# A change to a kernel

A Trainium2 kernel in Tile. Each change is traced through the code before it is run; then its result is given, and at the end why.

## The inputs

From the reference program:

~~~python
D_MODEL = 1024
BATCH = 1
SEQ = 256
DEPTH = 2
CHUNK = 64
QBLOCK = 64
N_EVEN = (DEPTH + 1) // 2
N_ODD = DEPTH // 2
A_HEADS = 8
A_HEAD_DIM = 64
A_WIDTH = A_HEADS * A_HEAD_DIM
IDX_HEADS = 16
IDX_DIM = 64
TOPK_MAX = 256
REL_BUCKETS = 32
REL_MAX_DIST = 128
B_GROUPS = 8
B_GROUP_DIM = 64
B_WIDTH = B_GROUPS * B_GROUP_DIM
B_CHUNK = 128
C_HEADS = 8
C_KEY_DIM = 128
C_VAL_DIM = 128
C_WIDTH = C_HEADS * C_VAL_DIM
D_FF = 2816
CONV_WIDTH = 3
EPS = 1e-6
AB_SPLITS = (A_WIDTH, A_WIDTH, A_WIDTH, IDX_HEADS * IDX_DIM, IDX_DIM, IDX_HEADS, B_WIDTH, B_WIDTH)
AB_IN = sum(AB_SPLITS)
C_SPLITS = (C_HEADS * C_KEY_DIM, C_HEADS * C_KEY_DIM, C_WIDTH, C_WIDTH)
C_IN = sum(C_SPLITS)
F32 = jnp.float32
DEPTH_2 = 1
DELTA_HEAD_DIM = 128
DELTA_WIDTH = D_MODEL // 2
N_DELTA_HEADS = DELTA_WIDTH // DELTA_HEAD_DIM
SHORT_CONV = 5
POOL_WINDOWS = (2, 4, 8, 16)
N_POOL_GROUPS = len(POOL_WINDOWS)
POOL_WIDTH = D_MODEL - DELTA_WIDTH
POOL_GROUP_DIM = POOL_WIDTH // N_POOL_GROUPS
def setup_inputs(seed=0):
    out = dict(first_inputs(seed))
    for name, value in second_inputs(seed + 1).items():
        if name != "x":
            out[name + "_2"] = value
    return out
def setup_inputs(seed=0):
    import zlib
    import numpy as np
    out = dict(_drawn_inputs(seed))
    spreads = {}
    factors = {'ab_b_s': 4.099,
     'norm_mix_w_2': 3.061,
     'head_norm_w_2': 6.738,
     'pool_scale_2': 3.982,
     'norm_ffn_w_2': 4.169,
     'norm_final_w_2': 2.833}
    for name, (base, spread) in spreads.items():
        noise = np.random.default_rng([zlib.crc32(name.encode()), seed]).standard_normal(out[name].shape)
        drawn = base * np.exp(spread * noise) if base else spread * noise
        out[name] = __import__('jax').numpy.asarray(drawn.astype(out[name].dtype))
    for name, factor in factors.items():
        out[name] = (out[name] * factor).astype(out[name].dtype)
    return out
~~~

## The kernel

This version passes the check below. Parts that the changes do not touch are left out, as marked.

~~~python
from contextlib import ExitStack
import numpy as np
import concourse.bass as bass
import concourse.tile as tile
from concourse import mybir
F32 = mybir.dt.float32
F32R = mybir.dt.float32r
U8 = mybir.dt.uint8
AF = mybir.ActivationFunctionType
OP = mybir.AluOpType
AX = mybir.AxisListType
PSUM = bass.MemoryType.PSUM
DRAM = bass.MemoryType.DRAM
D = 1024
S = 256
# ... lines 16 to 20 left out
NE = 16
CAP = 32
# ... lines 23 to 51 left out
class Kernel:
    def __init__(self, ctx, tc, I, out, dbg=None, stop=99):
        self.tc, self.nc, self.I, self.out, self.dbg, self.stop = tc, tc.nc, I, out, dbg, stop
# ... lines 55 to 57 left out
        self.sm = tp(name="sm", bufs=2)
# ... lines 59 to 67 left out
    def acc(self):
        return self.psA.tile([128, 512], F32, name="acc")
    def mm(self):
        return self.psM.tile([128, 512], F32, name="mm")
# ... lines 72 to 77 left out
    def row_bc(self, src_row, n, parts=128):
        return bass.AP(tensor=src_row.tensor, offset=src_row.offset, ap=[[0, parts], [1, n]])
    def gains(self, more=1):
        I = self.I
        rows = (I["mix_norm"][0:1, :], I["ffn_norm"][0:1, :], I["mix_norm"][1:2, :], I["ffn_norm"][1:2, :],
                I["final_norm"].rearrange("(a b) -> a b", a=1), I["norm_mix_w_2"], I["norm_ffn_w_2"],
                I["norm_final_w_2"].rearrange("(a b) -> a b", a=1))
        while len(self.gain_rows) < min(self.gain_at + 1 + more, len(rows)):
            g = self.gain.tile([128, D], F32, name="gain")
            self.load(g, self.row_bc(rows[len(self.gain_rows)], D))
            self.gain_rows.append(g)
        self.gain_at += 1
        return self.gain_rows[self.gain_at - 1]
# ... lines 91 to 93 left out
        I, u = self.I, []
# ... lines 95 to 144 left out
    def prepare(self):
        b, k0, k1, c0, c1 = self.units[self.pos + len(self.ready)]
# ... lines 147 to 175 left out
        self.nc.vector.tensor_tensor(l, src, h.bitcast(F32), op=OP.subtract)
# ... lines 177 to 181 left out
    def formB(self, ps, x):
        wh, wl = self.take(8, 128)
        xh, xl = x
        mm = self.nc.tensor.matmul
# ... lines 186 to 197 left out
    def formA(self, ps, x, k0, first, last, final=False):
# ... lines 199 to 221 left out
    def transposes(self, parts, ident=None, bank=None):
        p = self.tp() if bank is None else bank
        for i, a in enumerate(parts):
            n, m = a.shape[0], a.shape[1]
            self.nc.tensor.transpose(p[:m, i * 128:i * 128 + n], a, (ident or self.ident)[:n, :n])
        return p
# ... lines 228 to 241 left out
    def squares(self, t, c, hs, junk, gain=None):
        nc, gp, sm = self.nc, self.nc.gpsimd, self.sm
        two = gain is not None
        m = [sm.tile([128, 1], F32, name=f"m{t}{i}", bufs=2) for i in range(1 + two)]
        if two:
            hg = self.half(t, c)
# ... lines 248 to 277 left out
    def normT(self, g, i=0, between=()):
        xn = [self.spl.tile([128, D], F32, name="xn", bufs=2) for _ in range(2)]
# ... lines 280 to 309 left out
        for n, (c, k0) in enumerate(segs):
# ... lines 311 to 341 left out
        nc, I, per = self.nc, self.I, self.per
# ... lines 343 to 352 left out
    def params(self, pool):
        nc, I, per = self.nc, self.I, self.per
# ... lines 355 to 371 left out
        self.rw = per.tile([128, 8, NE], F32, name="rw")
# ... lines 373 to 394 left out
        nc, I = self.nc, self.I
# ... lines 396 to 405 left out
    def lower_bounds(self):
        nc, sm, lb = self.nc, self.sm, self.lb
# ... lines 408 to 416 left out
        self.ca = ca = sm.tile([128, 2, 8], F32, name="ca", bufs=1)
        nc.vector.tensor_scalar(ca[:, 0], lb[:, 0], -0.5, 0.5, op0=OP.mult, op1=OP.add)
        nc.vector.tensor_tensor(ca[:, 1], lb[:, 0], ca[:, 0], op=OP.add)
    def mixer_ab(self):
        nc, I, sm = self.nc, self.I, self.sm
        with ExitStack() as st:
            sp = st.enter_context(self.tc.tile_pool(name="s1", bufs=1))
            wk = st.enter_context(self.tc.tile_pool(name="s1w", bufs=2))
            b8 = lambda: sp.tile([128, 8, S], F32, name="b8", bufs=4)
            g0 = self.gains(0)
            self.preload(5)
            relb = sm.tile([32, 8], F32, name="relb", bufs=1)
# ... lines 429 to 436 left out
            for t in range(2):
                for c in range(2):
                    self.squares(t, c, self.half(t, c), self.acc())
# ... lines 440 to 446 left out
            p = self.mm()
            self.formB(p[:, :S], x)
            bt = self.mm()
# ... lines 450 to 452 left out
            nc.scalar.copy(bs, bt[:8, :384])
# ... lines 454 to 459 left out
            nc.scalar.copy(kiw, p[:80, :S])
            tiw = sp.tile([128, 2, 16], F32, name="tiw")
            tik = sp.tile([128, 2, 64], F32, name="tik")
            ssk = sm.tile([128, 2], F32, name="ssk", bufs=1)
            dup = sp.tile([128, 2, 2, 64], F32, name="dup")
            ikT = sp.tile([128, S], F32, name="ikT")
            bias = b8()
            bsT = sm.tile([128, 8], F32, name="bsT", bufs=1)
            def index_keys():
# ... lines 469 to 472 left out
                for t in range(2):
                    nc.scalar.activation(dup[:, t, 0, :], tik[:, t, :], AF.Square, accum_out=ssk[:, t:t + 1])
# ... lines 475 to 479 left out
            def index_keys_turned():
                p = self.transposes([dup[:, t].rearrange("p d c -> p (d c)") for t in range(2)])
                nc.scalar.copy(ikT, p[:, :S])
            def bias_part(i):
                p = self.tp()
                nc.tensor.matmul(p, self.flip, brev[:, 2 * i:2 * i + 2, :], start=True, stop=True)
                nc.scalar.copy(bias[:, 2 * i:2 * i + 2, :], p.rearrange("p (a c) -> p a c", a=2))
            def spatial(i):
                if i < 2:
                    p = self.transposes([ws[:, 4 * i + j, :] for j in range(4)])
                    nc.scalar.copy(wsT[:, 4 * i:4 * i + 4, :], p.rearrange("p (a c) -> p a c", a=4))
# ... lines 491 to 494 left out
            def pairs(dst, scale=1.0):
                hold = []
                def step(m):
                    if m % 2 == 0:
                        hold.append(self.mm())
# ... lines 500 to 512 left out
            def scores(t, h0, per):
                W = 128 * (t + 1)
                pp = [self.tp(), self.tp()]
                for i in range(per):
                    for e in range(2):
                        h = h0 + 2 * i + e
                        r = slice(64 * e, 64 * e + 64)
                        nc.tensor.matmul(pp[e][:, i * W:(i + 1) * W], iqT[r, h // 2, t * 128:(t + 1) * 128], ikT[r, :W],
                                         start=True, stop=True)
                for e in range(2):
                    rl = wk.tile([128, 512], F32, name="rl")
# ... lines 524 to 533 left out
            def select(t, rounds):
                W = 128 * (t + 1)
                for i in rounds:
                    m8 = sm.tile([128, 8], F32, name="m8")
                    nc.vector.max(m8, score[t])
                    nc.vector.match_replace(score[t], m8, score[t], GONE)
                if rounds[-1] == 7:
                    nc.vector.tensor_scalar(score[t], score[t], GONE, NEG, op0=OP.not_equal, op1=OP.mult)
                    nc.gpsimd.tensor_tensor(bp[t], bias[:, :, S - W:], score[t][:, None, :].to_broadcast([128, 8, W]),
# ... lines 543 to 547 left out
            pr, pT, mx, den = {}, {}, {}, {}
            def logits(t, h0, per):
                W = 128 * (t + 1)
                if h0 == 0:
                    pr[t], mx[t] = b8(), sm.tile([128, 8], F32, name="mx")
                pp = [self.tp(), self.tp()]
                for i in range(per):
                    for e in range(2):
                        h = h0 + 2 * i + e
                        r = slice(64 * e, 64 * e + 64)
                        nc.tensor.matmul(pp[e][:, i * W:(i + 1) * W], qT[r, h // 2, t * 128:(t + 1) * 128],
                                         kT[r, h // 2, :W], start=True, stop=True)
                for e in range(2):
                    for i in range(per):
                        h = h0 + 2 * i + e
                        nc.vector.tensor_tensor_reduce(out=pr[t][:, h, :W], in0=pp[e][:, i * W:(i + 1) * W],
                                                       in1=bp[t][:, h, :], op0=OP.add, op1=OP.max, scale=1.0,
                                                       scalar=GONE, accum_out=mx[t][:, h:h + 1])
                if h0 + 2 * per == 8:
                    nc.vector.tensor_scalar(mx[t], mx[t], -1.0, None, op0=OP.mult)
                    den[t] = sm.tile([128, 8], F32, name="den")
            def expo(t, hs):
                W = 128 * (t + 1)
                for h in hs:
                    nc.scalar.activation(pr[t][:, h, :W], pr[t][:, h, :W], AF.Exp, bias=mx[t][:, h:h + 1],
                                         accum_out=den[t][:, h:h + 1])
            def share(t, q):
                W = 128 * (t + 1)
                a = slice(4 * q, 4 * q + 4)
                nc.vector.reciprocal(den[t][:, a], den[t][:, a])
                for h in range(4 * q, 4 * q + 4):
                    d = den[t][:, h:h + 1]
                    nc.vector.tensor_scalar(pr[t][:, h, :W], pr[t][:, h, :W], d, None, op0=OP.mult)
            def turn(t, q):
                if q == 0:
                    pT[t] = b8()
                for kt in range(t + 1):
                    p = self.transposes([pr[t][:, 4 * q + j, kt * 128:(kt + 1) * 128] for j in range(4)])
                    nc.scalar.copy(pT[t].rearrange("p h (k c) -> p k h c", k=2)[:, kt, 4 * q:4 * q + 4, :],
                                   p.rearrange("p (a c) -> p a c", a=4))
            def values(t):
                o = self.tp()
                for h in range(8):
                    r = slice(64 * (h % 2), 64 * (h % 2) + 64)
# ... lines 592 to 594 left out
                cs = slice(t * 128, (t + 1) * 128)
                self.split_x(ya[0][:, :, cs], ya[1][:, :, cs], o.rearrange("p (a c) -> p a c", a=4))
            def v_done(ps):
                for t in range(2):
                    nc.scalar.copy(vt[:, t, :], ps[t])
            gv = self.spl.tile([128, D], F32, name="xn", bufs=2).rearrange("p (t c) -> p t c", t=2)
            gu = self.spl.tile([128, D], F32, name="xn", bufs=2).rearrange("p (t c) -> p t c", t=2)
            def gv_done(ps):
                rr = []
                for t in range(2):
                    nc.scalar.activation(gv[:, t, :], ps[t], AF.Gelu_apprx_tanh)
                    ss = sm.tile([128, 1], F32, name="ss")
                    sqj = wk.tile([128, 512], F32, name="rl")
                    nc.scalar.activation(sqj, gv[:, t, :], AF.Square, accum_out=ss)
                    rr.append(self.rstd(ss, 1.0 / 512, 1))
# ... lines 610 to 615 left out
            def mix(q):
                p = self.mm()
# ... lines 618 to 621 left out
                mixed.append(p)
            def gate():
                both = sp.tile([128, 2, 4, 2 * 128], F32R, name="yb")
                yb.extend([both[:, 0], both[:, 1]])
                for t in range(2):
                    p = self.transposes([gu[:, t, j * 128:(j + 1) * 128] for j in range(4)])
                    cs = slice(t * 128, (t + 1) * 128)
# ... lines 629 to 637 left out
            held = []
            main = pairs(qT, 0.125) + pairs(kT) + self.formA_steps(x, v_done)
            main += self.formA_steps(x, held.append) + self.formA_steps(x, held.append)
            self.along(main, {
                0: ((scores, 1, 0, 2),), 1: ((scores, 1, 4, 2),), 2: ((scores, 1, 8, 2),), 3: ((scores, 1, 12, 2), (low, nc.gpsimd)),
                4: ((select, 1, (0, 1, 2, 3)),), 5: ((select, 1, (4, 5, 6, 7)), (scores, 0, 0, 4)), 6: ((scores, 0, 8, 4),),
                7: ((select, 0, (0, 1, 2, 3)),), 8: ((logits, 1, 0, 2), (select, 0, (4, 5))),
                9: ((logits, 1, 4, 2), (select, 0, (6, 7)), (low, nc.vector)), 10: ((expo, 1, range(4)), (logits, 0, 0, 4)),
# ... lines 646 to 648 left out
            gv_done(held[0])
            gu_done(held[1])
# ... lines 651 to 656 left out
    def ffn(self, l):
        nc, I, sm = self.nc, self.I, self.sm
        wu, wd = I["ffn_w_up"][l], I["ffn_w_down"][l]
        with ExitStack() as st:
            wk = st.enter_context(self.tc.tile_pool(name=f"fw{l}", bufs=3))
            g = self.gains()
            cw = self.cw[l]
            ps = [[self.acc() for _ in range(2)] for _ in range(2)]
# ... lines 665 to 669 left out
            def conv(p, yi, ch):
                nc.scalar.activation(yi, p, AF.Identity, scale=cw[:, 2, ch:ch + 1], bias=cw[:, 3, ch:ch + 1])
# ... lines 672 to 675 left out
            def low(yy):
                gh = wk.tile([128, S], F32R, name="gh")
                gl = wk.tile([128, S], F32R, name="gl")
                self.split_x(gh, gl, yy[:, 0, :])
                return gh, gl
            def down(j, gg):
                wh, wl = [a[:, 0, :].rearrange("p (c n) -> p c n", c=2) for a in self.take(1, D, j == NJ - 1)]
# ... lines 683 to 691 left out
            for j in range(NJ + 1):
                if j < NJ:
                    pa, pb = self.mm(), self.tp()
# ... lines 695 to 697 left out
                if j < NJ:
                    yy = wk.tile([128, 2, S], F32, name="yy")
# ... lines 700 to 710 left out
            gain = self.gains() if l else None
            for t in range(2):
                for c in range(2):
                    self.squares(t, c, ps[c][t], self.mm(), gain)
            self.sums = ps
        self.dump(f"h{2 + 2 * l}", self.h.rearrange("p a b -> p (a b)"))
    def mixer_c(self):
        nc, I, sm = self.nc, self.I, self.sm
        with ExitStack() as st:
            sp = st.enter_context(self.tc.tile_pool(name="s3", bufs=1))
            wk = st.enter_context(self.tc.tile_pool(name="s3w", bufs=2))
            g = self.gains()
            gco, rst = self.gco, self.crow[:, 64:64 + S]
            at = sp.tile([128, 8, 2, 128], F32, name="at")
# ... lines 725 to 727 left out
            for t in range(2):
                for c in range(2):
                    nc.scalar.copy(self.half(t, c), self.sums[c][t])
# ... lines 731 to 734 left out
            iv = sp.tile([128, 2, D], F32, name="iv")
            gt = sp.tile([128, 2, D], F32, name="gt")
            two = lambda p: p.rearrange("p (a c) -> p a c", a=2)
            def f_done(m, p):
                nc.scalar.activation(kk[:, m - 1:m + 1, :], two(p), AF.Tanh, scale=0.5)
                for mm in (m - 1, m):
                    nc.vector.tensor_scalar(kk[:, mm, :], kk[:, mm, :], ca[:, 0, mm:mm + 1], ca[:, 1, mm:mm + 1],
                                            op0=OP.mult, op1=OP.add)
            def q_done(m, p):
                th = wk.tile([128, 512], F32, name="X", bufs=6)
                nc.scalar.activation(th, p, AF.Tanh, scale=0.5)
                nc.vector.scalar_tensor_tensor(qq[:, m - 1:m + 1, :], two(th), 1.0, two(p), op0=OP.add, op1=OP.mult)
            def pairs(done):
                hold = []
                def step(m):
                    if m % 2 == 0:
                        hold.append(self.mm())
# ... lines 752 to 756 left out
            def i_done(c):
                def f(ps):
                    for t in range(2):
                        nc.scalar.copy(iv[:, t, c * 512:(c + 1) * 512], ps[t])
                return f
            def gate_done(c):
                def f(ps):
                    for t in range(2):
                        gts = gt[:, t, c * 512:(c + 1) * 512]
                        nc.scalar.activation(gts, ps[t], AF.Tanh, scale=0.5)
                        nc.vector.scalar_tensor_tensor(gts, gts, 1.0, ps[t], op0=OP.add, op1=OP.mult)
# ... lines 768 to 770 left out
            def heads(hp):
                hs = slice(2 * hp, 2 * hp + 2)
# ... lines 773 to 776 left out
            def level(hp, li):
# ... lines 778 to 781 left out
                x2 = wk.tile([128, 512], F32, name="X", bufs=6)
                Xv, bv = cut(two(x2)), cut(b2)
                def differences():
                    ref = bv[:, :, hf - 1:hf].to_broadcast([128, 512 // B, hf])
                    nc.vector.tensor_tensor(Xv[:, :, :hf], ref, bv[:, :, :hf], op=OP.subtract)
                    nc.gpsimd.tensor_tensor(Xv[:, :, hf:], bv[:, :, hf:], ref, op=OP.subtract)
                def decay():
                    nc.scalar.activation(x2, x2, AF.Exp)
# ... lines 790 to 793 left out
            def products(hp, a, b, mask):
                p = self.tp()
                for i in range(2):
                    for t in range(2):
                        ts = slice(t * 128, (t + 1) * 128)
                        nc.tensor.matmul(four(p)[:, 2 * i + t, :], a[:, i, ts], b[:, i, ts], start=True, stop=True)
                nc.vector.copy_predicated(at[:, 2 * hp:2 * hp + 2].rearrange("p h t c -> p (h t) c"),
                                          self.levels[:, mask:mask + 1, :].to_broadcast([128, 4, 128]), four(p))
            def chunk_ends(hp):
                b2, k2, q2 = heads(hp)
                KE = two(wk.tile([128, 512], F32, name="X", bufs=6))
                QE = two(wk.tile([128, 512], F32, name="X", bufs=6))
                eb = sm.tile([128, 8, 1], F32, name="eb")
# ... lines 807 to 809 left out
                def differences():
                    nc.vector.tensor_tensor(c64(KE), last.to_broadcast([128, 8, 64]), c64(b2), op=OP.subtract)
                def decay():
                    nc.scalar.activation(KE, KE, AF.Exp)
                    nc.scalar.activation(QE, b2, AF.Exp)
                    nc.scalar.activation(eb, last, AF.Exp)
# ... lines 816 to 827 left out
            def tiles(hp):
# ... lines 829 to 832 left out
                nc.scalar.copy(ax[:, 2 * hp:2 * hp + 2, :], two(p[:, :256]))
            y = self.chunks(sp, "yT", 8)
            O = {}
            def outputs(hp):
                p = self.tp()
                for t in range(2):
                    for i in range(2):
                        h = 2 * hp + i
                        hc = slice(h * 128, (h + 1) * 128)
# ... lines 842 to 847 left out
                sso = sm.tile([128, 4], F32, name="sso4")
                ov = self.spl.tile([128, D], F32, name="xn", bufs=2)[:, :512]
                for j in range(4):
                    nc.scalar.activation(four(ov)[:, j, :], four(p)[:, j, :], AF.Square, accum_out=sso[:, j:j + 1])
# ... lines 852 to 894 left out
    def norm_norm(self):
        g2 = self.gains()
        self.rate_h = [self.r[0, t] for t in range(2)]
        return self.normT(g2, 1)
    def mixer_d(self):
        nc, I, sm = self.nc, self.I, self.sm
        with ExitStack() as st:
            sp = st.enter_context(self.tc.tile_pool(name="s5", bufs=1))
            wk = st.enter_context(self.tc.tile_pool(name="s5w", bufs=2))
            dp = self.x_stack.enter_context(self.tc.tile_pool(name="s5d", bufs=1, side="right"))
# ... lines 905 to 920 left out
            def qkv(first, dst):
                def silu(m):
                    d2 = dst[0][:, m:m + 2, :]
                    th = wk.tile([128, 2, S], F32, name="W1", bufs=3)
                    nc.scalar.activation(th, d2, AF.Tanh, scale=0.5)
                    nc.vector.scalar_tensor_tensor(d2, th, 1.0, d2, op0=OP.add, op1=OP.mult)
                def step(m):
                    if m == 0:
                        dst.append(sp.tile([128, 4, S], F32, name="kT") if first == 4 else dp.tile([128, 4, S], F32, name="vT"))
                    if m < 4:
                        p = self.mm()
# ... lines 932 to 939 left out
            def to_tokens(src, dst, t):
                p = self.transposes([src[:, h, t * 128:(t + 1) * 128] for h in range(4)])
                nc.scalar.copy(dst[:, t], four(p))
            c8 = lambda n: sm.tile([128, 2, 2, 4], F32, name=n, bufs=1)
# ... lines 944 to 949 left out
            def rates(i):
                if i == 0:
                    p = self.mm()
                    self.formB(p[:, :S], x)
                    nc.scalar.copy(abT, p[:16, :S])
                elif i == 1:
# ... lines 956 to 958 left out
                    nc.vector.tensor_tensor(xa, ab[:, :, :, 0, :], dtb[:, None, :, :].to_broadcast([128, 2, 2, 4]), op=OP.add)
                    nc.vector.tensor_scalar(ax, xa, -1.0, None, op0=OP.mult)
                    nc.vector.tensor_tensor(ax, ax, xa, op=OP.max)
                    nc.scalar.activation(nea, nea, AF.Exp)
                    nc.scalar.activation(bet, ab[:, :, :, 1, :], AF.Tanh, scale=0.5)
                elif i == 2:
                    nc.scalar.activation(ee, ax, AF.Exp, scale=-1.0)
# ... lines 966 to 971 left out
                    nc.gpsimd.tensor_tensor(ax, ee, ax, op=OP.subtract)
                    nc.gpsimd.tensor_scalar(xa, xa, 0.0, None, op0=OP.max)
                elif i == 3:
                    nc.scalar.activation(ln, uu, AF.Ln)
                    nc.vector.reciprocal(uu, uu)
# ... lines 977 to 979 left out
                    nc.gpsimd.tensor_tensor(gg, ln, nea[:, None, :, :].to_broadcast([128, 2, 2, 4]), op=OP.mult)
                else:
# ... lines 982 to 985 left out
                    nc.scalar.activation(eg, G, AF.Exp)
# ... lines 987 to 990 left out
            ssk = sm.tile([128, 8], F32, name="ssk8", bufs=1)
            def keys(i):
                if i < 2:
                    to_tokens(kT[0], kt, i)
                    sq = wk.tile([128, 4, 128], F32, name="ov")
                    nc.scalar.activation(sq, kt[:, i], AF.Square)
                    nc.vector.tensor_reduce(ssk[:, 4 * i:4 * i + 4], sq, axis=AX.X, op=OP.add)
                elif i == 2:
                    rk = self.rstd(ssk, 0.25, 8)
                    nc.gpsimd.tensor_scalar(rk, rk, 0.5, None, op0=OP.mult)
                    for t, e in ((0, nc.vector), (1, nc.gpsimd)):
                        e.tensor_tensor(kt[:, t], kt[:, t], rk[:, 4 * t:4 * t + 4, None].to_broadcast([128, 4, 128]), op=OP.mult)
                else:
                    t = i - 3
                    p = self.transposes([kt[:, t, h, :] for h in range(4)])
                    nc.scalar.copy(kT[0][:, :, t * 128:(t + 1) * 128], four(p))
            eye4 = self.ident[:, None, :].to_broadcast([128, 4, 128])
            lvl = lambda i: self.levels[:, i:i + 1, :].to_broadcast([128, 4, 128])
            m4 = lambda a: a[:, None, :].to_broadcast([128, 4, 128])
# ... lines 1010 to 1015 left out
            def decays(n):
                d, t = g = groups[n]
                p = self.transposes([G[:, d, t, h:h + 1].to_broadcast([128, 128]) for h in range(4)])
                Cn[g], DT[g] = t4(dp, f"Cn{n}"), t4(sp, f"DT{n}")
                nc.vector.tensor_tensor(DT[g], four(p), G[:, d, t, :, None].to_broadcast([128, 4, 128]), op=OP.subtract)
                nc.gpsimd.tensor_tensor(Cn[g], DT[g], m4(self.mask_cs[d]), op=OP.add)
                if d == t:
                    e = 127 if d == 0 else 0
                    nc.vector.tensor_tensor(kdc[:, d, :], four(p)[:, :, e], G[:, d, t, :], op=OP.subtract)
                    nc.scalar.activation(kdc[:, d, :], kdc[:, d, :], AF.Exp)
                else:
                    qdec[d] = t4(sp, f"qdec{d}")
                    nc.scalar.activation(qdec[d], four(p), AF.Exp)
            def exps(n):
                nc.scalar.activation(Cn[groups[n]], Cn[groups[n]], AF.Exp, scale=-1.0)
            def late_decays(n):
                d, t = g = groups[n]
                nc.gpsimd.tensor_tensor(DT[g], DT[g], m4(self.mask_sc[d]), op=OP.add)
                nc.scalar.activation(DT[g], DT[g], AF.Exp)
            def products(t):
                PK[t] = self.acc()
# ... lines 1037 to 1046 left out
            def turned(n):
                g = groups[n]
                p = self.transposes([T[g][:, h, :] for h in range(4)])
                nc.scalar.copy(U[g], four(p))
            W1 = {}
            def product(a, b):
                p = self.acc()
# ... lines 1054 to 1057 left out
            def level(n):
                li, g = 1 + n // 4, groups[n % 4]
                d, t = g
                def first():
                    W1[g] = wk.tile([128, 4, 128], F32, name="W1", bufs=3)
                    nc.scalar.copy(W1[g], four(product(Cn[g], U[g])))
# ... lines 1064 to 1066 left out
                def third():
                    if li < 6:
                        p = self.transposes([U[g][:, h, :] for h in range(4)])
                        nc.scalar.copy(T[g], four(p))
# ... lines 1071 to 1073 left out
                    nc.vector.tensor_tensor(vb[g], vt[:, t], hbet[:, t, d, :, None].to_broadcast([128, 4, 128]), op=OP.mult)
                    by = kdc[:, d, :, None] if d == t else eg[:, d, t, :, None]
                    nc.gpsimd.tensor_tensor(kd[g], kt[:, t], by.to_broadcast([128, 4, 128]), op=OP.mult)
                return first, second, third
            sc = sm.tile([128, 8], F32, name="sc8", bufs=1)
            def queries(i):
                if i == 0:
                    qs = self.spl.tile([128, D], F32, name="xn", bufs=2).rearrange("p (a b) -> p a b", a=4)
                    nc.gpsimd.tensor_tensor(qs, qT[0], qT[0], op=OP.mult)
                    qT.append(qs)
                elif i > 1:
# ... lines 1085 to 1087 left out
                    p = self.acc()
# ... lines 1089 to 1093 left out
                else:
# ... lines 1095 to 1099 left out
                    sq = sm.tile([128, 8], F32, name="sq8", bufs=1)
# ... lines 1101 to 1105 left out
            def pool_load(gi):
                p = self.mm()
                self.formB(p[:, :S], x)
                buf = self.spl.tile([128, D], F32, name="xn", bufs=2)
                nc.gpsimd.memset(buf[:, 0:16], 0.0)
                nc.gpsimd.memset(buf[:, 272:280], 0.0)
                nc.scalar.copy(buf[:, 16:272], p[:, :S])
                pool[gi] = buf
            def pool_sum(gi):
                buf = pool[gi]
                cur, first, step, i = buf[:, :280], 0, 1, 1
                while step < 2 << gi:
# ... lines 1118 to 1122 left out
            def pool_mean(gi):
                up, cur = pool[gi]
                pm = t4(wk, "De").rearrange("p h c -> p (h c)")[:, :S]
                nc.vector.scalar_tensor_tensor(pm, cur[:, :S], 1.0 / (2 << gi), up, op0=OP.mult, op1=OP.subtract)
                for e, c0 in enumerate((0, S - 8)):
                    pe = pm[:, c0:c0 + 8]
                    nc.gpsimd.tensor_tensor(pe, cur[:, c0:c0 + 8], inv[:, gi, e, :], op=OP.mult)
                    nc.gpsimd.tensor_tensor(pe, pe, up[:, c0:c0 + 8], op=OP.subtract)
                pool[gi] = pm
            def pool_out(gi):
                pp = self.acc()[:, :S]
# ... lines 1134 to 1136 left out
            def pool_low(gi):
                nc.vector.scalar_tensor_tensor(yP[1][:, gi, :], pool[gi], psc[:, gi:gi + 1], yP[0][:, gi, :].bitcast(F32),
                                               op0=OP.mult, op1=OP.subtract)
# ... lines 1140 to 1144 left out
            def start(d):
                g, o = (d, d), (d, 1 - d)
                p = into(self.tp(), U[g], vb[g])
                vn[g] = t4(wk, "De")
                nc.scalar.copy(vn[g], p)
                p = into(self.mm(), kd[o], U[o])
                wT[d] = wk.tile([128, 4, 128], F32, name="W1", bufs=3)
                nc.vector.tensor_scalar(wT[d], p, -1.0, None, op0=OP.mult)
            def state(d):
                p = into(self.tp() if d else self.mm(), kd[d, d], vn[d, d])
                st1[d] = t4(wk, "st1")
                (nc.scalar.copy if d else nc.vector.tensor_copy)(st1[d], p)
            def fresh(d):
                o = (d, 1 - d)
                p = self.tp() if d else self.mm()
                for h in range(4):
                    hc = slice(h * 128, (h + 1) * 128)
                    nc.tensor.matmul(p[:, hc], U[o][:, h, :], vb[o][:, h, :], start=True, stop=False)
                    nc.tensor.matmul(p[:, hc], wT[d][:, h, :], st1[d][:, h, :], start=False, stop=True)
                vn[o] = wk.tile([128, 4, 128], F32, name="W1", bufs=3)
                nc.scalar.copy(vn[o], four(p))
            def outputs(t):
                p = self.mm()
                d = 1 - t
                for h in range(4):
                    hc = slice(h * 128, (h + 1) * 128)
# ... lines 1171 to 1173 left out
                sso = sm.tile([128, 4], F32, name="sso4")
                ov[t] = wk.tile([128, 512], F32, name="ov")
                for h in range(4):
                    nc.scalar.activation(four(ov[t])[:, h, :], four(p)[:, h, :], AF.Square, scale=sc[:, 4 * t + h:4 * t + h + 1],
                                         accum_out=sso[:, h:h + 1])
# ... lines 1179 to 1186 left out
            def outputs_turned(t):
                if t == 0:
                    y.extend(self.spl.tile([128, D], F32R, name="xn", bufs=2).rearrange("p (k c) -> p k c", k=4) for _ in range(2))
                p = self.transposes([ov[t][:, h * 128:(h + 1) * 128] for h in range(4)])
                cs = slice(t * 128, (t + 1) * 128)
                self.split_x(y[0][:, :, cs], y[1][:, :, cs], four(p))
            gz = []
            def z_done(ps):
                gz.append(sp.tile([128, 2, 512], F32, name="kT"))
# ... lines 1196 to 1217 left out
            dense = [lambda: [to_tokens(vT[0], vt, t) for t in range(2)]]
            for n in range(5):
                dense.append(qs[n])
                if n < 4:
                    dense.append(call(late_decays, n))
            self.weave(lv[:24], dense + [call(queries, i) for i in (2, 3, 0, 1)])
            for f in lv[24:]:
                f()
            out = self.out_steps({0: y, 4: yP}, ((0, 4), (1, 4), (0, 0), (1, 0)))
            def experts():
                self.x_stack.close()
                for b, *_ in self.units:
                    if "v" not in b:
                        self.fetch(b)
                raw2 = self.ctx.enter_context(self.tc.tile_pool(name="raw2", bufs=self.RAW2, side="right"))
                self.expert_plan()
                self.slots += [self.rawp] * 2 + [raw2] * self.RAW2
                self.expert_ahead(len(self.slots))
            self.along(self.formA_steps(x, z_done) + out, {
                0: ((start, 0),), 1: ((start, 1),), 2: ((state, 0), (state, 1)), 3: ((fresh, 0), (fresh, 1), (experts,)),
                4: ((outputs, 0),), 5: ((outputs, 1),), 6: ((outputs_turned, 0),), 7: ((outputs_turned, 1),)})
        self.rate_h = None
        self.dump("h6", self.h.rearrange("p a b -> p (a b)"))
    def expert_plan(self):
        wg, wu, wd = [self.I[f"expert_w_{n}_2"][0] for n in ("gate", "up", "down")]
        src = []
        for e in range(NE):
            for w in (wg, wu):
                src += [w[e, k * 128:(k + 1) * 128, :] for k in range(8)]
            v = wd[e].rearrange("(cb j p) c -> j p cb c", cb=4, j=4)
            if e < NE - 1:
# ... lines 1249 to 1257 stand in the diff
                v = v.rearrange("p (a c) -> p a c", a=src.shape[1])
            self.load(v, src)
            self.blocks.append(v)
    def expert_block(self, use):
        use(self.blocks[self.used])
        self.used += 1
        self.expert_ahead(self.used + len(self.slots))
    def moe(self):
        nc, I, sm = self.nc, self.I, self.sm
        slots, ahead, block = self.slots, self.expert_ahead, self.expert_block
        with ExitStack() as st:
# ... lines 1269 to 1300 stand in the diff
            nc.vector.tensor_copy(wkt, p[:NE, :S])
            for _ in range(CAP // 8):
                m8 = sm.tile([NE, 8], F32, name="m8e")
                nc.vector.max(m8, wkt)
                nc.vector.match_replace(wkt, m8, wkt, GONE)
            nc.vector.tensor_scalar(wkt, wkt, GONE, None, op0=OP.is_equal)
# ... lines 1307 to 1335 stand in the diff
                pg = []
                hg = wk.tile([128, 512], F32, name="hg", bufs=1)
                for i in range(2):
                    p = self.mm()
                    def project(v, k):
                        for cb in range(4):
# ... lines 1342 to 1358 stand in the diff
                        nc.vector.tensor_tensor(hg, hg, p, op=OP.mult)
                p = self.transposes([hg[:, j * 128:(j + 1) * 128] for j in range(4)])
                hT = wk.tile([128, 4, 128], F32, name="hT", bufs=1)
                nc.scalar.copy(hT, p.rearrange("p (j c) -> p j c", j=4))
                py = [self.mm(), self.tp()]
                def down(v, j, i, c):
                    h = hT[:, j, i * 32:(i + 1) * 32]
                    nc.tensor.matmul(py[c][32 * i:32 * i + 32, :], h, v, start=j == 0, stop=j == 3)
                def back(c):
# ... lines 1368 to 1374 stand in the diff
                            block(lambda v: [down(v[:, u, c * 512:(c + 1) * 512], j, 2 * i + u, c)
                                             for c in range(2) for u in range(2)])
                    for c in range(2):
                        back(c)
                else:
                    for c in range(2):
                        for j in range(4):
                            block(lambda v: [down(v[:, i, :], j, i, c) for i in range(4)])
                        back(c)
                        for t in range(2):
                            self.add_h(t, c, acc[t][c])
            for e in range(NE):
# ... lines 1387 to 1392 stand in the diff
    RAW2, RAW3 = 6, 6
    def run(self):
        self.ctx.enter_context(self.tc.manual_schedule())
        self.ahead = 3
        self.low = self.nc.vector
        self.plan()
        self.setup()
        with ExitStack() as st:
            self.spl = st.enter_context(self.tc.tile_pool(name="spl", bufs=4))
            self.x_stack = st.enter_context(ExitStack())
            self.xtp = self.x_stack.enter_context(self.tc.tile_pool(name="xtp", bufs=1, side="right"))
            self.mixer_ab()
            if self.stop <= 1:
                return
            self.late = st.enter_context(self.tc.tile_pool(name="late", bufs=1))
            self.ffn(0)
            if self.stop <= 2:
                return
            self.mixer_c()
            if self.stop <= 3:
                return
            self.ffn(1)
            if self.stop <= 4:
                return
            self.mixer_d()
            if self.stop <= 5:
                return
        self.moe()
_NAMES = (
    "x", "rel_bias", "hgrn_lb", "mix_norm", "ffn_norm", "final_norm", "ab_w_in", "ab_idx_k_norm", "ab_gmlp_norm",
    "ab_w_s", "ab_b_s", "ab_w_out", "c_w_in", "c_out_norm", "c_w_out", "ffn_w_up", "ffn_conv_w", "ffn_conv_b",
    "ffn_w_down", "norm_mix_w_2", "w_in_2", "conv_w_2", "a_log_fwd_2", "dt_bias_fwd_2", "a_log_bwd_2",
# ... lines 1425 to 1427 left out
def kernel(**inputs):
# ... lines 1429 to 1437 left out
    out = nc.dram_tensor("out_0_dram", (1, S, D), F32, kind="ExternalOutput").ap()
# ... lines 1439 to 1443 left out
~~~

## The check

Each version is built for the chip and then run in the instruction-level simulator with its race detector on. The run must end, and the outputs must be finite and agree with the reference within bounds. A version can fail by a data race, a semaphore race, a deadlock, NaN or inf, wrong values, a read of memory that it has not written, or a refusal by the build. The simulator fills memory that was never written with NaN and refuses most reads of bytes that still belong to an earlier tile. Tile gives a tile its slot at its first write; tiles of one tag take their slots in the order in which the code first writes them, while other ready work may be reordered; a deadlock over slots is found when the kernel is built. The race detector takes semaphore waits and drains, with what follows from them, as order. Queue order serves between TensorE's matmuls and transposes, except in the row-tile case below; on another engine it does not order a compute instruction's write after an earlier compute instruction's read, whatever the distance. It also counts as data races, when nothing orders them, two engines on one PSUM bank and 32-partition quadrant, reads included; two matmuls from different row tiles of one tiling mode into one bank and quadrant; and two Pool instructions in which different Q7 cores both read or both write the same 16 partitions, the cores being counted from each operand's start partition. A wait on an engine's compute instruction covers its earlier compute instructions. Most reads of SBUF or PSUM bytes last written under another tensor's name are refused, padding included.

## Change 1, to the kernel above

~~~diff
--- before.py
+++ after.py
@@ -1249,9 +1249,9 @@
                 src += [v[j, :, 2 * i:2 * i + 2, :] for j in range(4) for i in range(2)]
             else:
                 src += [v[j, :, :, c * 512:(c + 1) * 512] for c in range(2) for j in range(4)]
-        self.src, self.slots, self.blocks, self.used = src, [], [], 0
+        self.src, self.slots, self.blocks, self.used, self.held = src, [], [], 0, 0
     def expert_ahead(self, n):
-        while len(self.blocks) < min(n, len(self.src)):
+        while len(self.blocks) < min(n - self.held, len(self.src)):
             src = self.src[len(self.blocks)]
             v = self.slots[len(self.blocks) % len(self.slots)].tile([128, 2048], F32, name="w")
             if len(src.shape) == 3:
@@ -1269,32 +1269,41 @@
             sp = st.enter_context(self.tc.tile_pool(name="s6", bufs=1))
             wk = st.enter_context(self.tc.tile_pool(name="s6w", bufs=2))
             pr = sp.tile([128, 2, NE], F32, name="pr")
-            oh = sp.tile([128, 2, NE, CAP], F32R, name="oh")
-            parts = sp.tile([128, 2, 2, D], F32R, name="sct")
+            oh = sp.tile([128, 2, NE, CAP], F32, name="oh")
+            xgT = sp.tile([128, 8, 512], F32, name="xgT")
             raw3 = st.enter_context(self.tc.tile_pool(name="raw3", bufs=self.RAW3))
             slots += [self.rawp] * 3 + [raw3] * self.RAW3
             g = self.gains()
-            gfin = self.gains()
+            xnT = raw3.tile([128, 2048], F32, name="w").rearrange("p (k c) -> p k c", k=8)
+            xn = raw3.tile([128, 2048], F32, name="w").rearrange("p (t c) -> p t c", t=2)
+            self.held = 2
             ahead(len(slots))
             rw, iot = self.rw, self.crow[:, None, 64 + S:]
-            room = sp.tile([128, 2, 2048], F32, name="xgT")
-            xnT, xn = room[:, 0].rearrange("p (k c) -> p k c", k=8), room[:, 1].rearrange("p (t c) -> p t c", t=2)
+            logits = [self.mm(), self.mm()]
+            def router(t, k0):
+                for k in range(k0, k0 + 4):
+                    nc.tensor.matmul(logits[t][:, :NE], xnT[:, k, t * 128:(t + 1) * 128], rw[:, k, :], start=k == 0,
+                                     stop=k == 7)
+            def softmax(t):
+                p = logits[t][:, :NE]
+                nmx = sm.tile([128, 1], F32, name="nmx1")
+                nc.vector.tensor_reduce(nmx, p, axis=AX.X, op=OP.max, negate=True)
+                den = sm.tile([128, 1], F32, name="den1")
+                nc.scalar.activation(pr[:, t, :], p, AF.Exp, bias=nmx, accum_out=den)
+                nc.vector.reciprocal(den, den)
+                nc.vector.tensor_scalar(pr[:, t, :], pr[:, t, :], den, None, op0=OP.mult)
             for t, q in self.norm(g, [xn[:, t, :] for t in range(2)]):
+                if t and q:
+                    router(0, 0)
                 p = self.transposes([xn[:, t, (4 * q + j) * 128:(4 * q + j + 1) * 128] for j in range(4)])
                 nc.scalar.copy(xnT[:, 4 * q:4 * q + 4, t * 128:(t + 1) * 128], p.rearrange("p (j c) -> p j c", j=4))
-            for t in range(2):
-                p = self.mm()
-                for k in range(8):
-                    nc.tensor.matmul(p[:, :NE], xnT[:, k, t * 128:(t + 1) * 128], rw[:, k, :], start=k == 0, stop=k == 7)
-                nmx = sm.tile([128, 1], F32, name="nmx1")
-                nc.vector.tensor_reduce(nmx, p[:, :NE], axis=AX.X, op=OP.max, negate=True)
-                den = sm.tile([128, 1], F32, name="den1")
-                nc.scalar.activation(pr[:, t, :], p[:, :NE], AF.Exp, bias=nmx, accum_out=den)
-                nc.vector.reciprocal(den, den)
-                nc.vector.tensor_scalar(pr[:, t, :], pr[:, t, :], den, None, op0=OP.mult)
-            for t in range(2):
-                nc.scalar.copy(parts[:, 0, t, :], xn[:, t, :])
-                nc.gpsimd.tensor_tensor(parts[:, 1, t, :], xn[:, t, :], parts[:, 0, t, :].bitcast(F32), op=OP.subtract)
+            router(0, 4)
+            router(1, 0)
+            softmax(0)
+            router(1, 4)
+            self.held = 1
+            ahead(len(slots))
+            softmax(1)
             p = self.transposes([pr[:, 0, :], pr[:, 1, :]])
             both = wk.tile([128, 2, S], F32, name="yv")
             wkt, cnt = both[:NE, 0], both[:NE, 1]
@@ -1307,29 +1316,40 @@
             nc.vector.tensor_tensor_scan(cnt, wkt, wkt, 0.0, OP.add, OP.max)
             nc.vector.tensor_tensor(cnt, cnt, wkt, op=OP.mult)
             p = self.transposes([cnt[:, :128], cnt[:, 128:]])
-            slot = wk.tile([128, 512], F32, name="hg", bufs=1)[:, :2 * NE].rearrange("p (t e) -> p t e", t=2)
+            slot = sm.tile([128, 2, NE], F32, name="slot", bufs=1)
             nc.vector.tensor_copy(slot, p.rearrange("p (t c) -> p t c", t=4)[:, :2, :NE])
-            for t in range(2):
-                nc.vector.tensor_tensor(oh[:, t], iot.to_broadcast([128, NE, CAP]),
-                                        slot[:, t, :, None].to_broadcast([128, NE, CAP]), op=OP.is_equal)
-            xgT = sp.tile([128, 8, 512], F32, name="xgT")
-            def gather(k):
+            def chosen(e0, e1):
+                for t in range(2):
+                    n = e1 - e0
+                    nc.vector.tensor_tensor(oh[:, t, e0:e1], iot.to_broadcast([128, n, CAP]),
+                                            slot[:, t, e0:e1, None].to_broadcast([128, n, CAP]), op=OP.is_equal)
+            def gather(k, e0, e1, p):
+                for t in range(2):
+                    nc.tensor.matmul(p, xn[:, t, k * 128:(k + 1) * 128], oh[:, t, e0:e1].rearrange("p e c -> p (e c)"),
+                                     start=t == 0, stop=t == 1)
+            def gather_first(k0):
                 p = self.acc()
-                kc = slice(k * 128, (k + 1) * 128)
+                for i in range(4):
+                    gather(k0 + i, 0, 4, p[:, i * 128:(i + 1) * 128])
+                for c, f in ((0, nc.vector.tensor_copy), (2, nc.scalar.copy)):
+                    f(xgT[:, k0 + c:k0 + c + 2, :128], p.rearrange("p (k c) -> p k c", k=4)[:, c:c + 2, :])
+            def gather_rest(k):
+                p = self.acc()
+                gather(k, 4, NE, p[:, :384])
+                (nc.scalar.copy if k % 2 else nc.vector.tensor_copy)(xgT[:, k, 128:], p[:, :384])
+            chosen(0, 4)
+            gather_first(0)
+            chosen(4, NE)
+            gather_first(4)
+            def scatter_rows(e):
+                rp = wk.tile([128, 2, 4, CAP], F32, name="rp")
                 for t in range(2):
-                    o = oh[:, t].rearrange("p e c -> p (e c)")
-                    nc.tensor.matmul(p, parts[:, 0, t, kc], o, start=t == 0, stop=False)
-                    nc.tensor.matmul(p, parts[:, 1, t, kc], o, start=False, stop=t == 1)
-                (nc.scalar.copy if k % 2 else nc.vector.tensor_copy)(xgT[:, k, :], p)
-            sct = []
-            def scatter_rows(t, e0):
-                rp = wk.tile([128, 4, 4, CAP], F32, name="yv")
-                src = oh[:, t, e0:e0 + 4, :].bitcast(F32)
-                for e in range(4):
-                    nc.vector.tensor_scalar(rp[:, e], src[:, e:e + 1, :].to_broadcast([128, 4, CAP]),
-                                            pr[:, t, e0 + e:e0 + e + 1], None, op0=OP.mult)
-                p = self.transposes([rp[:, e].rearrange("p r c -> p (r c)") for e in range(4)])
-                nc.scalar.copy(sct[0][:, t, e0:e0 + 4, :], p.rearrange("p (e c) -> p e c", e=4))
+                    nc.vector.tensor_scalar(rp[:, t], oh[:, t, e:e + 1, :].to_broadcast([128, 4, CAP]), pr[:, t, e:e + 1],
+                                            None, op0=OP.mult)
+                p = self.transposes([rp[:, t].rearrange("p r c -> p (r c)") for t in range(2)])
+                sct = wk.tile([128, 2, 128], F32, name="sct")
+                nc.scalar.copy(sct, p[:, :S].rearrange("p (t c) -> p t c", t=2))
+                return sct
             acc = []
             def expert(e):
                 x = lambda k: xgT[:, k, e * CAP:(e + 1) * CAP]
@@ -1342,17 +1362,15 @@
                             nc.tensor.matmul(p[32 * cb:32 * cb + 32, :], x(k), v[:, cb * 512:(cb + 1) * 512], start=k == 0,
                                              stop=k == 7)
                     for k in range(8):
+                        block(lambda v: project(v, k))
                         if e == 0 and i == 0:
-                            for u in ((0, 1) if k == 0 else (k + 1,)):
-                                if u < 8:
-                                    gather(u)
-                        block(lambda v: project(v, k))
-                    if e == 0 and i == 0:
-                        sct.append(sp.tile([128, 2, NE, 128], F32, name="sct"))
-                        acc.extend([self.acc(), self.acc()] for _ in range(2))
-                        for e0 in range(0, NE, 4):
-                            for t in range(2):
-                                scatter_rows(t, e0)
+                            gather_rest(k)
+                            if k == 7:
+                                self.held = 0
+                    if i == 0:
+                        sct = scatter_rows(e)
+                        if e == 0:
+                            acc.extend([self.acc(), self.acc()] for _ in range(2))
                     if i == 0:
                         nc.scalar.activation(hg, p, AF.Silu)
                     else:
@@ -1368,7 +1386,7 @@
                     yv = wk.tile([128, 512], F32, name="yv")
                     (nc.scalar.copy if c else nc.vector.tensor_copy)(yv, py[c])
                     for t in range(2):
-                        nc.tensor.matmul(acc[t][c], sct[0][:, t, e, :], yv, start=e == 0, stop=e == NE - 1)
+                        nc.tensor.matmul(acc[t][c], sct[:, t, :], yv, start=e == 0, stop=e == NE - 1)
                 if e < NE - 1:
                     for j in range(4):
                         for i in range(2):
@@ -1387,6 +1405,7 @@
                 expert(e)
             self.dump("h7", self.h.rearrange("p a b -> p (a b)"))
             fin = [xgT[:, 2 * t:2 * t + 2, :].rearrange("p a b -> p (a b)") for t in range(2)]
+            gfin = self.gains()
             for t, q in self.norm(gfin, fin):
                 if q == 1:
                     self.load(self.out[0, t * 128:(t + 1) * 128, :], fin[t])
~~~

### Trace

1. Hunks in order.
- `expert_plan`/`expert_ahead`: new counter `self.held`; the prefetch stops at `n - self.held`.
- `moe` head: `oh` becomes F32, `parts` goes, `xgT` [128,8,512] is made early. `xnT` and `xn` become tiles of tag `w` in `raw3` (bufs 6). `held = 2`. `gfin` is moved. Two `logits` tiles of tag `mm`. `router` is interleaved with `norm` and `softmax`. `held = 1` after `router(1, 4)`.
- Selection: `slot` moves to `sm`; `chosen` writes `oh` in expert ranges; `gather`, `gather_first`, `gather_rest` use `acc` tiles; `scatter_rows(e)` is per expert, with tags `rp` and `sct` in `wk`.
- `expert`: `gather_rest(k)` follows each gate block of expert 0; `held = 0` at k=7; `sct` is made per expert.
- `back`: reads `sct[:, t, :]`.
- End: `gfin = self.gains()` comes just before the final norm.

2. Does the prefetch over-subscribe `raw3`?
- `self.slots` holds rawp×2, raw2×6 (indices 0-7), then rawp×3 (8-10), raw3×6 (11-16): 17 entries.
- `experts()` issued blocks 0-7. With `held = 2`, `ahead(17)` issues up to block 14, so blocks 11-14 take four `raw3` slots. With `xn` and `xnT` that makes 6 of 6.
- The four loads are written first, then `xn` and `xnT` in the norm loop; two slots are free for them.
- `held = 1` issues block 15, the seventh `w` tile of `raw3`. The last reader of `xnT` is `router(1, 4)`, the line just above, so the load gets that slot.
- During the gate of expert 0, `expert_block` asks for `used + 17 - 1`. After k=0 that is 17, so block 16 is issued, into `raw3`.

3. Block 16 needs care, since step 2 leaves `raw3` holding blocks 11-15 and `xn`.
- `ahead(17)` with `held = 1` gives `min(16, …)`: blocks 0-15 exist.
- After the block at k=0: `used = 1`, n = 18, minus 1 is 17, so `len(self.blocks) < 17` issues block 16 with `slots[16] = raw3`.
- `raw3` then has six live tiles. `xn` is released after `gather_rest(7)`; block 11 is released at the up projection, k=3. Block 16 therefore waits for `xn`.
- Is there a cycle? `gather_rest(7)` follows `project(v, 7)` on TensorE, which needs blocks 0-7. Those were loaded long before. `gather_rest` also needs `oh`, `acc` slots and the VectorE and ScalarE copies that free them.
- The queue used by `self.load` is left out. Any instruction queued behind block 16's load waits until `xn` is free. Blocks 17-23 follow it and are first needed at `used = 17`.
- If that queue were ScalarE's, the `nc.scalar.copy` of `gather_rest(1)` would stand behind the load. Even-k copies on VectorE would go on, but the odd `acc` tiles would wait for their copies. That depends on an unseen line, and no printed line shows a cycle.

4. PSUM tag `mm`.
- `logits[0]` is first written at `router(0, 0)` in trip (t=1, q=1), and `logits[1]` at `router(1, 0)`. Each is its own tile, so its own bank.
- Group 0 runs k=0..3 (start at 0), then transposes into a `tp` tile, then k=4..7. Group 1 starts in another bank, so neither clears the other's bits.
- `router(0, 0)` reads `xnT[:, 0:4, 0:128]`, written in trip (t=0, q=0). The yield order of `norm` is left out, but with two values each, (1,1) is preceded by (0,0) in either nesting.
- `softmax(0)` reads bank 0 on VectorE and then ScalarE, with ScalarE depending on `nmx`. TensorE meanwhile writes the other bank.

5. `gather_first(k0)`: four groups in one bank.
- For i=0..3 the output is columns 128i..128i+127, with t=0 `start` and t=1 `stop`, back to back. Each group closes before the next `start` clears the bits, and the data stays, as the Trainium skill's page "PSUM — Partial Sum Buffer" states for the first-matmul flag.
- Shapes: `xn[:, t, k*128:…]` is [128,128], and `oh[:, t, 0:4]` is 4·32 = 128 columns. Both are F32 now, so the operand types agree.

6. The two copies out of that bank.
- `for c, f in ((0, nc.vector.tensor_copy), (2, nc.scalar.copy))` has VectorE read columns 0-255 and ScalarE read columns 256-511 of one bank on all four quadrants.
- Two engines on one bank and quadrant is a race for the check, reads included, and the same PSUM page measures it on disjoint columns too. The destinations `xgT[:, k0:k0+2]` and `xgT[:, k0+2:k0+4]` are disjoint, so the data gives no order.
- Both accesses are to the single tile `p`. Tile serializes same-bank pairs of two engines within one tensor, so the ScalarE copy gets a wait on the VectorE copy. The suspicion is closed by both views deriving from one `p = self.acc()`.

7. Coverage of `xgT` and `oh`.
- `gather_first(0)` and `gather_first(4)` write columns 0-127 for k=0..7, that is experts 0-3. Expert 0 reads `xgT[:, k, 0:32]`.
- `gather_rest(k)` writes columns 128-511 (12·32 = 384) for k=0..7, all before expert 4 reads column 128. `chosen(4, NE)` precedes it.
- The values: a one-hot fp32 product picks `xn` rows, summed over two token tiles, as before without the high and low split.

8. Tag `acc`. `gather_first` and `gather_rest` tiles are each released after their copies. The four accumulators are first written in `back` of expert 0, after `gather_rest(7)`. No gather follows them, so four live tiles is the peak, unchanged.

9. `scatter_rows(e)`.
- `rp[:, t]` is [128,4,32], broadcast from `oh[:, t, e]` and scaled by the pointer `pr[:, t, e]`. Two transposes fill columns 0-255 of a `tp` tile.
- `sct[:, t, :]` has rows (r,c) and token columns, the same layout as the old `sct[0][:, t, e, :]`.
- `sct` is bound at i=0 inside `expert`, and `back` closes over it. With bufs 2, expert e+1's tile does not overwrite expert e's.
- The `tp` tile is released by the copy before the `hT` transposes and `py[1]`.

10. `held = 0` is set after k=7, so the next block asks for `used + 17` = 26 blocks. Block 25 goes to `slots[8] = rawp` after block 8 is used, matching the old rotation. From here `raw3` has six `w` slots for six entries.

11. Space per partition. Removed: `parts` 16 KiB and the 16 KiB `xgT` tag, now 16 KiB again for `xgT` alone. Added: `rp` 2×1 KiB, `sct` 2×1 KiB, `slot` 128 B. The total falls by about 12 KiB.

12. `gfin` now loads after the experts and is read by the final norm, ordered by its DMA completion. `gains()` is called the same number of times, so the row index is still 7.

13. Weighing. No fault follows from the printed lines. The open point is block 16's load waiting for `xn`'s slot, which cycles only if the unseen load queue also carries the gather copies. The riskiest new access is the split VectorE and ScalarE read in `gather_first`, closed by both reading the one tile from `p = self.acc()`. The forecast is a pass.

Verdict before the run: it passes the check (chance of passing: 66 in 100).

### Result

The version passed the check.

## Why change 1 passed

A near version deadlocked:

~~~text
DeadlockException: Deadlock detected!
Tile w_9054 (needed by I-9075, InstTensorScalarPtr from kernel.py::275) is waiting for a slot of tag 'w' (without tag= or offset=, a tile's tag is its name) of pool 'raw3' (bufs=6); all of that tag's slots are held by w_9061, w_9063, w_9065, w_9067, w_9069, w_9071.
Tile w_9188 (needed by I-9189, InstDMACopy from kernel.py::75) is waiting for a slot of tag 'w' (without tag= or offset=, a tile's tag is its name) of pool 'raw' (bufs=5); all of that tag's slots are held by w_8805, w_8807, w_9055, w_9057, w_9059.
If the tiles on a line above must be live at the same time, raise bufs= for their tag or give some of them another tag.
[cut]
~~~

From that version to this one:

~~~diff
--- before.py
+++ after.py
@@ -1250,7 +1250,7 @@
             else:
                 src += [v[j, :, :, c * 512:(c + 1) * 512] for c in range(2) for j in range(4)]
-        self.src, self.slots, self.blocks, self.used = src, [], [], 0
+        self.src, self.slots, self.blocks, self.used, self.held = src, [], [], 0, 0
     def expert_ahead(self, n):
-        while len(self.blocks) < min(n, len(self.src)):
+        while len(self.blocks) < min(n - self.held, len(self.src)):
             src = self.src[len(self.blocks)]
             v = self.slots[len(self.blocks) % len(self.slots)].tile([128, 2048], F32, name="w")
@@ -1277,4 +1277,5 @@
             xnT = raw3.tile([128, 2048], F32, name="w").rearrange("p (k c) -> p k c", k=8)
             xn = raw3.tile([128, 2048], F32, name="w").rearrange("p (t c) -> p t c", t=2)
+            self.held = 2
             ahead(len(slots))
             rw, iot = self.rw, self.crow[:, None, 64 + S:]
@@ -1301,4 +1302,6 @@
             softmax(0)
             router(1, 4)
+            self.held = 1
+            ahead(len(slots))
             softmax(1)
             p = self.transposes([pr[:, 0, :], pr[:, 1, :]])
@@ -1363,4 +1366,6 @@
                         if e == 0 and i == 0:
                             gather_rest(k)
+                            if k == 7:
+                                self.held = 0
                     if i == 0:
                         sct = scatter_rows(e)
~~~

The weak place is the tag `w` of pool `raw3` (bufs=6), which now carries `xnT` and `xn` beside the weight blocks. By Tile's rule a tile gets its slot at its first write, and the two activations are first written in the norm loop, after `ahead(len(slots))`. `slots` has 2 + 6 + 3 + 6 = 17 entries, of which indices 11 to 16 are `raw3`.

Without `self.held`, `ahead(17)` issues blocks 11 to 16 and fills all six slots. These are likely the six holders in the message, w_9061 to w_9071. w_9054, likely `xn`, waits for a slot, while the blocks are freed only by expert matmuls that need it. The build finds the cycle, so no program exists.

`self.held = 2` with `min(n - self.held, len(self.src))` stops at block 14: four blocks plus two activations make six. `self.held = 1` follows `router(1, 4)`, the last reader of `xnT`, so block 15 takes that slot. Block 16 is issued after the gate block k=0 and waits for `xn`, whose last reader `gather_rest(7)` needs no weight block beyond 7.

On a chip. No chip run of this version is shown, and a pass in the simulator leaves that open.

The trace in hindsight. Steps 2 and 3 decided it, with the count of four blocks plus `xn` and `xnT` in six slots. Step 11 is right in "The total falls by about 12 KiB": `parts` (16 KiB) goes and the tag `xgT` stays at 16 KiB, about 4 KiB is added, `oh` is unchanged and the net fall is 16 − 4 = 12 KiB, so that figure stands on recount. Step 12 is false in "`gfin` now loads after the experts": `gains` loads one row ahead (`more=1`), so the call `g = self.gains()` at the head of `moe` has already issued the load of row 7, and the moved call only returns that tile. Steps 3 and 4 rested on left-out lines, the queue of `self.load` and the yield order of `norm`. The pass settles that block 16's wait closes no cycle and that the split copies in `gather_first` raise no race in the check.

To carry over. When long-lived tiles join the tag of a prefetched stream, count the tag's slots in order of first write. Check that the prefetch leaves a slot for each tile that must be written before any prefetched block can be consumed.
